# A change to a kernel

A Trainium2 kernel in Tile. Each change is traced through the code before it is run; then its result is given, and at the end why.

## The inputs

From the reference program:

~~~python
D_MODEL = 1024
BATCH = 1
SEQ = 512
DEPTH = 2
EPS = 1e-6
GM_WIDTH = 512
GM_GROUPS = 4
GM_GROUP_DIM = GM_WIDTH // GM_GROUPS
GM_CHUNK = 128
SSM_INNER = 1024
SSM_HEAD_DIM = 64
SSM_HEADS = SSM_INNER // SSM_HEAD_DIM
SSM_GROUPS = 2
SSM_STATE = 128
SSM_CONV = 4
SSM_CONV_DIM = SSM_INNER + 2 * SSM_GROUPS * SSM_STATE
SSM_CHUNK = 128
DA_HEADS = 4
DA_HEAD_DIM = 64
DA_V_DIM = 2 * DA_HEAD_DIM
DA_QK_WIDTH = DA_HEADS * 2 * DA_HEAD_DIM
DA_WIDTH = DA_HEADS * DA_V_DIM
ROPE_DIM = DA_HEAD_DIM // 4
ROPE_THETA = 500000.0
Q_BLOCK = 128
N_BRANCH = 3
IN_SIZES = (GM_WIDTH, GM_WIDTH, SSM_INNER, SSM_CONV_DIM, SSM_HEADS, DA_QK_WIDTH, DA_QK_WIDTH, DA_WIDTH, N_BRANCH * D_MODEL)
IN_DIM = sum(IN_SIZES)
FFN_DIM = 2816
FFN_CONV = 3
GROUP_WIDTH = D_MODEL // 2
D_MIX = 3 * GROUP_WIDTH
BLOCK = 128
RMS_EPS = 1e-6
NEG_INF = -1e30
MLA_HEADS = 8
MLA_NOPE_DIM = 64
MLA_ROPE_DIM = 32
MLA_QK_DIM = MLA_NOPE_DIM + MLA_ROPE_DIM
MLA_V_DIM = 64
MLA_Q_LORA = 256
MLA_KV_LORA = 128
def setup_inputs(seed=0):
    out = dict(first_inputs(seed))
    for name, value in second_inputs(seed + 1).items():
        if name != "x":
            out[name + "_2"] = value
    return out
def setup_inputs(seed=0):
    import zlib
    import numpy as np
    out = dict(_drawn_inputs(seed))
    spreads = {}
    factors = {'gm_v_norm_g': 3.641,
     'ssm_conv_b': 2.909,
     'da_lambda': 5.764,
     'ffn_conv_b': 2.833,
     'norm_g_2': 4.779,
     'mla_q_a_norm_2': 25.238,
     'mla_kv_a_norm_2': 27.442,
     'mla_q_norm_2': 24.798,
     'mla_k_norm_2': 25.443,
     'swa_q_norm_2': 39.779,
     'swa_k_norm_2': 39.856,
     'swa_sinks_2': 62.272}
    for name, (base, spread) in spreads.items():
        noise = np.random.default_rng([zlib.crc32(name.encode()), seed]).standard_normal(out[name].shape)
        drawn = base * np.exp(spread * noise) if base else spread * noise
        out[name] = jnp.asarray(drawn.astype(out[name].dtype))
    for name, factor in factors.items():
        out[name] = (out[name] * factor).astype(out[name].dtype)
    return out
~~~

## The kernel

This version passes the check below. Parts that the changes do not touch are left out, as marked.

~~~python
import heapq
import math
from contextlib import ExitStack
import numpy as np
import concourse.bass as bass
import concourse.tile as tile
from concourse import mybir
from concourse._compat import with_exitstack
F32 = mybir.dt.float32
F32R = mybir.dt.float32r
I32 = mybir.dt.int32
AF = mybir.ActivationFunctionType
ALU = mybir.AluOpType
AX = mybir.AxisListType
PSUM = bass.MemoryType.PSUM
P = 128
T = 512
NT = T // P
D = 1024
KD = D // P
EPS = 1e-6
NSLOT = 68
NPM = 4
GM = 512
SSM = 1024
NH = 16
HD = 64
FFN = 2816
KF = FFN // P
C_U, C_V, C_Z, C_XBC, C_DT, C_GATE = 0, 512, 1024, 2048, 3584, 5136
MH, MQ = 8, 96
MSCALE = MQ ** -0.5
# ... lines 33 to 42 left out
    def rope(inv):
        ang = (pos[:, None] * inv[None, :]).astype(f).astype(np.float64)
        c, s = np.cos(ang).astype(f), np.sin(ang).astype(f)
        r = np.stack([c, s, -s], axis=0).reshape(3, NT, P, inv.size)
        return np.ascontiguousarray(r.transpose(2, 1, 0, 3)).reshape(P, -1)
# ... lines 48 to 57 left out
def columns(v):
    return v.reshape(-1, P, *v.shape[1:]).swapaxes(0, 1).reshape(P, -1)
def rows(v):
    return np.broadcast_to(v.reshape(1, -1), (P, v.size))
PACK = {
# ... lines 63 to 75 left out
PACKED = {src for items in PACK.values() for _, src, _, _ in items}
def lay_out(inputs):
    data = {n: np.ascontiguousarray(inputs[n]) for n in _INS if n not in PACKED}
    for key, items in PACK.items():
        data[key] = np.ascontiguousarray(np.stack(
            [np.concatenate([f(inputs[src][l]) for _, src, f, _ in items], axis=1) for l in range(2)]))
    kvb = data["mla_w_kvb_2"]
    data["mla_w_kvb_2"] = np.ascontiguousarray(kvb.reshape(*kvb.shape[:2], 8, 2, 64).swapaxes(2, 3).reshape(kvb.shape))
    data.update(shape_consts())
    return data
class _Eng:
    def __init__(self, rec, key, real):
        self.rec, self.key, self.real = rec, key, real
    def __getattr__(self, name):
        return lambda *args, **kw: self.rec.record(self.key, self.real, name, args, kw)
class Op:
    __slots__ = ("seq", "prio", "eng", "fn", "cost", "lat", "bufs", "succ", "cnt", "ready", "start", "dma", "table")
class Order:
    HOP = 170.0
    TABLES = {AF.Gelu_apprx_tanh: 0, AF.Silu: 1, AF.Exp: 2}
    HOPS = {("pe", "act"): 197.0, ("pe", "dve"): 196.0, ("act", "dve"): 150.0, ("dve", "act"): 130.0,
            ("act", "pe"): 270.0, ("dve", "pe"): 285.0}
    FREED = {"pe": 197.0, "act": 270.0, "dve": 285.0}
    SAME = {"dve": 127.0, "act": 153.0}
    def __init__(self, nc):
        self.nc = nc
        self.ops, self.hist, self.caps, self.rows = [], {}, {}, {}
        self.bonus = 0
        self.tensor = _Eng(self, "pe", nc.tensor)
        self.vector = _Eng(self, "dve", nc.vector)
        self.scalar = _Eng(self, "act", nc.scalar)
        self.gpsimd = _Eng(self, "pool", nc.gpsimd)
        self.sync = _Eng(self, "sp", nc.sync)
    def note(self, ap, tag, cap, row):
        name = ap.tensor.name
        self.caps[name] = (tag, cap)
        self.rows[name] = row
        return ap
    def span(self, ap):
        row = self.rows[ap.tensor.name]
        lo = ap.offset % row
        return lo, lo + 1 + sum((n - 1) * abs(st) for st, n in list(ap.ap)[1:])
    @staticmethod
    def free(ap):
        n = 1
        for d in ap.shape[1:]:
            n *= d
        return n
    def cost(self, key, name, out, ins, kw):
# ... lines 125 to 128 left out
        if key == "pe":
# ... lines 130 to 133 left out
            return 2 * max(n / 1.2 + 2.5, 109.0)
        aps = sum(1 for k in ("scale", "bias", "scalar", "scalar1", "scalar2") if isinstance(kw.get(k), bass.AP))
        if key == "act":
            return 0.833 * n + (52 if psum else 93) + 93 * aps + (93 if kw.get("accum_out") is not None else 0)
# ... lines 138 to 142 left out
        fast = name in ("tensor_copy", "tensor_scalar", "tensor_scalar_mul", "tensor_scalar_add", "tensor_single_scalar")
        return (0.52 if fast and not psum and not two else 1.04) * n + 68 + 61 * min(aps, 1)
    def record(self, key, real, name, args, kw):
        after = kw.pop("after", None)
# ... lines 147 to 191 left out
    def hop(self, op, s, kind):
        if op.dma is not None:
            return self.HOP
        if op.eng == s.eng:
            return self.SAME.get(op.eng, 0.0) if kind else 0.0
        return self.HOPS.get((op.eng, s.eng), self.HOP)
# ... lines 198 to 331 left out
    KEEP = ("pe", "dve", "act", "pool", "sp")
    def issue(self, tc):
        edge = mybir.DependencyInfo(mybir.DependencyClass.NoSync, mybir.DependencyReason.DATA)
        last = {}
        for op in self.schedule():
            f, args, kw = op.fn
            ins = f(*args, **kw).ins
            if op.eng in self.KEEP and op.eng in last:
                tc.add_manual_dep(ins, last[op.eng], edge, reason="order")
            last[op.eng] = ins.name
class Kern:
    def __init__(self, ctx, tc, a):
# ... lines 344 to 346 left out
        self.cp = e(tc.tile_pool(name="cp", bufs=1))
        self.wp = e(tc.tile_pool(name="wp", bufs=1))
        self.heap = e(tc.tile_pool(name="heap", bufs=NSLOT))
        self.sp = e(tc.tile_pool(name="sp", bufs=1))
        self.dp = e(tc.tile_pool(name="dp", bufs=2, space=bass.MemoryType.DRAM))
        self.pm = e(tc.tile_pool(name="pm", bufs=NPM, space=PSUM))
        self.px = e(tc.tile_pool(name="px", bufs=8 - NPM, space=PSUM))
        self.n = 0
        w = a["cst"].shape[1]
        self.ident = self.tile(self.cp, [P, P], F32, "ident", "ident", 1)
# ... lines 357 to 359 left out
        self.cst = c = self.tile(self.cp, [P, w], F32, "cst", "cst", 1)
# ... lines 361 to 364 left out
        self.ones_r = self.tile(self.cp, [P, P], F32R, "ones_r", "ones_r", 1)
# ... lines 366 to 368 left out
    def tile(self, pool, shape, dt, name, tag, cap):
        self.n += 1
        t = pool.tile(shape, dt, name=f"{name}_{self.n}", tag=tag, bufs=cap)
        row = 1
        for d in shape[1:]:
            row *= d
        return self.nc.note(t, tag, cap, row)
    def slot(self, name, shape=None, dt=F32):
        return self.tile(self.heap, shape or [P, T], dt, name, "s", NSLOT)
    def small(self, name, n, dt=F32):
        if n <= 16:
            return self.tile(self.sp, [P, n], dt, name, "m16", 64)
        return self.tile(self.sp, [P, n], dt, name, "m64", 24)
    def param(self, name, n):
        return self.tile(self.cp, [P, n], F32, name, name, 1)
    def pmain(self):
        return self.tile(self.pm, [P, T], F32, "pm", "pm", NPM)
    def pmix(self):
        return self.tile(self.px, [P, T], F32, "px", "px", 8 - NPM)
    def pack(self, key, l, eng=None):
        items = PACK[key]
        t = self.param(key, sum(i[3] for i in items))
        (eng or self.nc.gpsimd).dma_start(out=t, in_=self.a[key][l])
        q, o = {}, 0
        for nm, _, _, n in items:
            q[nm] = t[:, o:o + n]
            o += n
        return q
# ... lines 397 to 410 left out
    def split(self, src, name, hi_eng="s"):
        nc = self.nc
        sh = [src.shape[0], src.shape[-1]]
        h = self.slot(name + "h", sh, F32R)
        l = self.slot(name + "l", sh, F32R)
        if hi_eng == "s":
            nc.scalar.copy(out=h, in_=src)
        else:
            nc.vector.tensor_copy(out=h, in_=src)
        nc.vector.tensor_sub(out=l, in0=src, in1=h.bitcast(F32))
        return h, l
    def split_scaled(self, src, scale, name):
        nc = self.nc
        h, l = self.slot(name + "h", dt=F32R), self.slot(name + "l", dt=F32R)
        nc.scalar.activation(out=h, in_=src, func=AF.Copy, scale=scale)
        nc.vector.scalar_tensor_tensor(out=l, in0=src, scalar=scale, in1=h.bitcast(F32), op0=ALU.mult, op1=ALU.subtract)
        return h, l
    def wload(self, w, k0, nk, cols, bonus=1000000):
# ... lines 429 to 431 left out
        wr = self.tile(self.wp, [P, nk, n], F32, "wr", "wr", 4)
# ... lines 433 to 437 left out
        wh = self.tile(self.wp, [P, nk, n], F32R, "wh", "wh", 3)
        wl = self.tile(self.wp, [P, nk, n], F32R, "wl", "wl", 3)
# ... lines 440 to 443 left out
    def mm3(self, ps, ah, al, bh, bl, first, last):
        mm = self.nc.tensor.matmul
        mm(ps, ah, bh, start=first, stop=False)
        mm(ps, ah, bl, start=False, stop=False)
        return mm(ps, al, bh, start=False, stop=last)
    def evict(self, f, j, ps):
        nc = self.nc
        keep, nc.bonus = nc.bonus, 1000000
        f(j, ps)
        nc.bonus = keep
    def fm(self, w, cols, xs, evict, pre=None):
        K = len(xs)
        nt = sum(c[1] for c in cols) // P
        ps = [self.pmix() if self.alt else self.pmain() for _ in range(nt)]
        for k0 in range(0, K, 2):
            wh, wl = self.wload(w, k0, 2, cols)
            for j in range(nt):
                s = slice(j * P, (j + 1) * P)
                for kk in range(2):
                    k = k0 + kk
                    op = self.mm3(ps[j], wh[:, kk, s], wl[:, kk, s], xs[k][0], xs[k][1], k == 0, k == K - 1)
                if k0 + 2 == K:
                    self.evict(evict, j, ps[j])
            if k0 == 0 and pre is not None:
                pre(op)
    def tm(self, w, c0, n, xs, evict, pre=None):
        K = len(xs)
        ps = [self.pmain() for _ in range(NT)]
        for k0 in range(0, K, 2):
            if self.early is not None:
                pair, self.early = [(wh[:, 0, :], wl[:, 0, :]) for wh, wl in self.early], None
            else:
                wh, wl = self.wload(w, k0, 2, [(c0, n)])
                pair = [(wh[:, kk, :], wl[:, kk, :]) for kk in range(2)]
            for t in range(NT):
                s = slice(t * P, (t + 1) * P)
                for kk in range(2):
                    k = k0 + kk
                    op = self.mm3(ps[t][:, :n], xs[k][0][:, s], xs[k][1][:, s], *pair[kk],
                                  k == 0, k == K - 1)
                if k0 + 2 == K:
                    self.evict(evict, t, ps[t])
            if k0 == 0 and pre is not None:
                pre(op)
    def sumsq(self, x):
        nc = self.nc
        if self.ssq is None:
            self.ssq = self.slot("ssq")
            nc.scalar.activation(out=self.ssq, in_=x, func=AF.Square)
        else:
            t = self.slot("sq")
            nc.scalar.activation(out=t, in_=x, func=AF.Square)
            nc.vector.tensor_add(out=self.ssq, in0=self.ssq, in1=t)
    def norm(self, x, gain, spill=True):
# ... lines 498 to 513 left out
        for part, first in ((rh, True), (rl, False)):
            dg = self.slot("dg", [P, NT, P], F32R)
            nc.vector.tensor_tensor(out=dg, in0=self.ident.unsqueeze(1).to_broadcast([P, NT, P]),
                                    in1=part.bitcast(F32).unsqueeze(2).to_broadcast([P, NT, P]), op=ALU.mult)
            nc.tensor.matmul(pb, self.ones_r, dg.rearrange("p t s -> p (t s)"), start=first, stop=not first)
        rb = self.slot("rb")
        nc.scalar.copy(out=rb, in_=pb)
        if spill:
            d = self.tile(self.dp, [P, KD, T], F32, "xd", "xd", 2)
# ... lines 523 to 525 left out
        def scaled():
            out = []
            for k in range(KD):
                h = self.slot("h")
                nc.vector.scalar_tensor_tensor(out=h, in0=x[k], scalar=gain[:, k:k + 1], in1=rb, op0=ALU.mult, op1=ALU.mult)
                out.append(self.split(h, "h"))
            return out
        return raw, r, rb, scaled
    def residual(self, w, xs):
        nc = self.nc
        new = [None] * KD
        for half in range(2):
            xr = []
            def pre(op, half=half, xr=xr):
                nc.bonus = 2000000
                for j in range(4):
                    x = self.slot("xr")
                    nc.sync.dma_start(out=x, in_=self.xd[:, half * 4 + j, :], after=op)
                    xr.append(x)
                nc.bonus = 0
            def f(j, ps, half=half, xr=xr):
                nc.vector.tensor_add(out=xr[j], in0=ps, in1=xr[j])
                self.sumsq(xr[j])
                new[half * 4 + j] = xr[j]
            self.fm(w, [(half * 512, 512)], xs, f, pre)
        return new
    def transpose_to(self, tiles, f0, fn=P):
        nc = self.nc
        ps = self.pmix()
        for t in range(NT):
            nc.tensor.transpose(ps[:fn, t * P:(t + 1) * P], tiles[t][:, f0:f0 + fn], self.ident)
        return ps
    def heads_evict(self, ps, nh, hd, gain, dst, ms, r=None, rs=None):
        nc = self.nc
        p3 = ps.rearrange("p (h d) -> p h d", d=hd)
        sq = self.slot("hsq", [P, nh * hd])
        nc.scalar.activation(out=sq, in_=ps, func=AF.Square, scale=hd ** -0.5 if rs is None else rs)
        nc.vector.tensor_reduce(out=ms, in_=sq.rearrange("p (h d) -> p h d", d=hd), axis=AX.X, op=ALU.add)
        g = gain.unsqueeze(1).to_broadcast([P, nh, hd])
        if r is None:
            nc.vector.tensor_tensor(out=dst, in0=p3, in1=g, op=ALU.mult)
        else:
            nc.vector.scalar_tensor_tensor(out=dst, in0=p3, scalar=r, in1=g, op0=ALU.mult, op1=ALU.mult)
    def rope(self, x, nh, half, tab, tok):
        nc = self.nc
        c, s, ns = (tab[:, tok, j, :] for j in range(3))
        x4 = x.rearrange("p h (c f) -> p h c f", c=2)
        A = self.slot("ra", [P, nh, 2, half])
        B = self.slot("rb", [P, nh, 2, half])
        nc.vector.tensor_tensor(out=A, in0=x4, in1=c.unsqueeze(1).unsqueeze(1).to_broadcast([P, nh, 2, half]), op=ALU.mult)
        nc.vector.tensor_tensor(out=B[:, :, 0, :], in0=x4[:, :, 1, :], in1=ns.unsqueeze(1).to_broadcast([P, nh, half]), op=ALU.mult)
        nc.vector.tensor_tensor(out=B[:, :, 1, :], in0=x4[:, :, 0, :], in1=s.unsqueeze(1).to_broadcast([P, nh, half]), op=ALU.mult)
        nc.vector.tensor_tensor(out=x4, in0=A, in1=B, op=ALU.add)
    def softmax_block(self, ps, bias, scale, init, mn, ssum, n):
        nc = self.nc
        p = self.slot("p", [P, n])
        nc.vector.tensor_tensor_reduce(out=p, in0=ps, in1=bias, scale=-scale, scalar=init,
                                       op0=ALU.add, op1=ALU.min, accum_out=mn)
        nc.scalar.activation(out=p, in_=p, func=AF.Exp, bias=mn, scale=-1.0, accum_out=ssum)
        return p
    def transpose_p(self, p, nb, eng):
        nc = self.nc
        ps = self.pmix()
        for b in range(nb):
            nc.tensor.transpose(ps[:, b * P:(b + 1) * P], p[:, b * P:(b + 1) * P], self.ident)
        pt = self.slot("pt", [P, nb * P])
        if eng == "s":
            nc.scalar.copy(out=pt, in_=ps[:, :nb * P])
        else:
            nc.vector.tensor_copy(out=pt, in_=ps[:, :nb * P])
        return pt
    def load_params1(self, l):
        nc = self.nc
        q = self.pn if l == 0 else self.pack("pn", l)
        q.update(self.pack("pa", l, nc.sync if l == 0 else None))
        q.update(self.pack("pb", l, nc.sync if l == 0 else None))
        lam_init = 0.8 - 0.6 * math.exp(-0.3 * l)
        d2 = self.small("d2", 2)
        tmp = self.slot("lamt", [P, 64])
        for j in range(2):
            nc.vector.scalar_tensor_tensor(out=tmp, in0=q["lam"][:, 128 * j:128 * j + 64], scalar=1.0,
                                           in1=q["lam"][:, 128 * j + 64:128 * j + 128],
                                           op0=ALU.mult, op1=ALU.mult, accum_out=d2[:, j:j + 1])
        nc.scalar.activation(out=d2, in_=d2, func=AF.Exp)
        q["nlam"] = self.param("nlam", 1)
        nc.vector.tensor_sub(out=q["nlam"], in0=d2[:, 1:2], in1=d2[:, 0:1])
        nc.vector.tensor_scalar_add(out=q["nlam"], in0=q["nlam"], scalar1=-lam_init)
        q["nega"] = self.param("nega", NH)
        nc.scalar.activation(out=q["nega"], in_=q["alog"], func=AF.Exp)
        nc.vector.tensor_scalar_mul(out=q["nega"], in0=q["nega"], scalar1=-1.0)
        q["slg2"] = self.param("slg2", 128)
        nc.vector.tensor_scalar_mul(out=q["slg2"], in0=q["slg"], scalar1=1.0 - lam_init)
        q["wt"] = self.param("wt", 512)
        nc.vector.tensor_tensor(out=q["wt"].rearrange("p (g t) -> p g t", g=4), in0=q["ws"].rearrange("p (g t) -> p g t", g=4),
                                in1=self.tri.unsqueeze(1).to_broadcast([P, 4, P]), op=ALU.mult)
        return q
    def gm_mix(self, q, u, v):
        nc = self.nc
        ms = self.small("gms", NT)
        for t in range(NT):
            sq = self.slot("gsq")
            nc.scalar.activation(out=sq, in_=v[t], func=AF.Square, scale=GM ** -0.5, accum_out=ms[:, t:t + 1])
        nc.vector.tensor_scalar_add(out=ms, in0=ms, scalar1=EPS)
        r = self.rsqrt(ms, NT)
        for t in range(NT):
            nc.vector.scalar_tensor_tensor(out=v[t], in0=v[t], scalar=r[:, t:t + 1], in1=q["vg"],
                                           op0=ALU.mult, op1=ALU.mult)
        y = []
        for g in range(4):
            s = slice(g * P, (g + 1) * P)
            ps = self.pmix()
            for t in range(NT):
                nc.tensor.matmul(ps[:, t * P:(t + 1) * P], v[t][:, s], q["wt"][:, s], start=True, stop=True)
            m = self.slot("gmm")
            nc.vector.tensor_tensor(out=m.rearrange("p (t s) -> p t s", t=NT), in0=ps.rearrange("p (t s) -> p t s", t=NT),
                                    in1=q["bs"][:, s].unsqueeze(1).to_broadcast([P, NT, P]), op=ALU.add)
            nc.vector.tensor_mul(out=u[g], in0=m, in1=u[g])
            y.append(u[g])
        return y
    def split_t(self, tiles, nf, name):
        return [self.split(self.transpose_to(tiles(f), (f % 4) * P), name) for f in range(nf)]
    def dt_prep(self, q, dtr):
        nc = self.nc
        n = NT * NH
        v = nc.vector
        x = self.small("dtx", n)
        v.tensor_tensor(out=x.rearrange("p (t h) -> p t h", t=NT), in0=dtr.rearrange("p (t h) -> p t h", t=NT),
                        in1=q["dtb"].unsqueeze(1).to_broadcast([P, NT, NH]), op=ALU.add)
        e = self.small("dte", n)
        nc.scalar.activation(out=e, in_=x, func=AF.Abs)
        nc.scalar.activation(out=e, in_=e, func=AF.Exp, scale=-1.0)
        d = self.small("dtd", n)
        v.tensor_scalar_add(out=d, in0=e, scalar1=2.0)
        v.reciprocal(out=d, in_=d)
        z = self.small("dtz", n)
        v.tensor_mul(out=z, in0=e, in1=d)
        z2 = self.small("dtz2", n)
        v.tensor_mul(out=z2, in0=z, in1=z)
        pl = self.small("dtp", n)
        ks = [1.0 / 17, 1.0 / 15, 1.0 / 13, 1.0 / 11, 1.0 / 9, 1.0 / 7, 1.0 / 5, 1.0 / 3]
        v.tensor_scalar_mul(out=pl, in0=z2, scalar1=ks[0])
        for kf in ks[1:]:
            v.scalar_tensor_tensor(out=pl, in0=pl, scalar=kf, in1=z2, op0=ALU.add, op1=ALU.mult)
        v.scalar_tensor_tensor(out=pl, in0=pl, scalar=1.0, in1=z, op0=ALU.add, op1=ALU.mult)
        v.tensor_scalar_max(out=x, in0=x, scalar1=0.0)
        dt = self.small("dt", n)
        v.scalar_tensor_tensor(out=dt, in0=pl, scalar=2.0, in1=x, op0=ALU.mult, op1=ALU.add)
        da = self.small("da", n)
        v.tensor_tensor(out=da.rearrange("p (t h) -> p t h", t=NT), in0=dt.rearrange("p (t h) -> p t h", t=NT),
                        in1=q["nega"].unsqueeze(1).to_broadcast([P, NT, NH]), op=ALU.mult)
        return dt, da
    def ssd(self, q, xbc, dtr):
        nc = self.nc
        dt, da = self.dt_prep(q, dtr)
        n = NT * NH
        ps = self.pmix()
        for j, m in enumerate((self.tri, self.strict, self.ones)):
            nc.tensor.matmul(ps[:, j * n:(j + 1) * n], m, da, start=True, stop=True)
        exs = self.slot("sex", [P, 3 * n])
        nc.scalar.activation(out=exs, in_=ps[:, 0:3 * n], func=AF.Exp)
        acum = self.small("acum", n)
        nc.vector.tensor_copy(out=acum, in_=ps[:, 0:n])
        pr = self.pmix()
        nc.tensor.transpose(pr[0:n, 0:P], acum, self.ident)
        arow = self.slot("arow", [P, P])
        nc.scalar.copy(out=arow[0:n, :], in_=pr[0:n, 0:P])
        ad = self.tile(self.dp, [n, P], F32, "ad", "ad", 2)
        nc.gpsimd.dma_start(out=ad, in_=arow[0:n, :])
        bt, ct = xbc[8:10], xbc[10:12]
        prev = [None, None]
        ys = []
        v8 = lambda ap: ap.rearrange("p (h d) -> p h d", d=HD)
        b8 = lambda ap: ap.unsqueeze(2).to_broadcast([P, 8, HD])
        for c in range(NT):
            cs = slice(c * P, (c + 1) * P)
            dtc = dt[:, c * NH:(c + 1) * NH]
            ex = lambda kind, h0, c=c: exs[:, kind * NT * NH + c * NH + h0:kind * NT * NH + c * NH + h0 + 8]
            ps = self.pmix()
            for g in range(2):
                nc.tensor.matmul(ps[:, g * P:(g + 1) * P], bt[g][:, cs], ct[g][:, cs], start=True, stop=True)
            cbm = self.slot("cbm", [P, 2, P])
            nc.vector.tensor_tensor(out=cbm, in0=ps[:, 0:256].rearrange("p (g t) -> p g t", g=2),
                                    in1=self.tri.unsqueeze(1).to_broadcast([P, 2, P]), op=ALU.mult)
            xs, xd, bk = [], [], None
            for hf in range(2):
                pt = self.pmix()
                for j in range(4):
                    nc.tensor.transpose(pt[:, j * P:(j + 1) * P], xbc[hf * 4 + j][:, cs], self.ident)
                x1 = self.slot("xs")
                nc.scalar.copy(out=x1, in_=pt)
                x2 = self.slot("xd")
                nc.vector.tensor_tensor(out=v8(x2), in0=v8(pt), in1=b8(dtc[:, hf * 8:hf * 8 + 8]), op=ALU.mult)
                xs.append(x1)
                xd.append(x2)
            if c < NT - 1:
                pt = self.pmix()
                for g in range(2):
                    nc.tensor.transpose(pt[:, g * P:(g + 1) * P], bt[g][:, cs], self.ident)
                bk = self.slot("bk", [P, 2, P])
                nc.scalar.copy(out=bk, in_=pt[:, 0:256])
            yh = []
            for hf in range(2):
                ms_ = []
                for hq in range(2):
                    h0 = c * NH + hf * 8 + hq * 4
                    m = self.slot("m", [P, 4, P])
                    nc.gpsimd.dma_start(out=m, in_=ad[h0:h0 + 4, :].rearrange("h t -> (h t)").partition_broadcast(P))
                    for hh in range(4):
                        nc.vector.tensor_scalar(out=m[:, hh, :], in0=m[:, hh, :], scalar1=acum[:, h0 + hh:h0 + hh + 1], scalar2=0.0,
                                                op0=ALU.subtract, op1=ALU.min)
                    nc.scalar.activation(out=m, in_=m, func=AF.Exp)
                    nc.vector.tensor_tensor(out=m, in0=m, in1=cbm[:, hf, :].unsqueeze(1).to_broadcast([P, 4, P]), op=ALU.mult)
                    ms_.append(m)
                pd = self.pmix()
                for hh in range(8):
                    nc.tensor.matmul(pd[:, hh * HD:(hh + 1) * HD], ms_[hh // 4][:, hh % 4, :], xd[hf][:, hh * HD:(hh + 1) * HD],
                                     start=True, stop=True)
                y = self.slot("y")
                nc.vector.tensor_tensor(out=v8(y), in0=v8(xs[hf]), in1=b8(q["dsk"][:, hf * 8:hf * 8 + 8]), op=ALU.mult)
                nc.vector.tensor_add(out=y, in0=y, in1=pd)
                if c > 0:
                    po = self.pmix()
                    nc.tensor.matmul(po, ct[hf][:, cs], prev[hf], start=True, stop=True)
                    yo = self.slot("yo")
                    nc.vector.tensor_tensor(out=v8(yo), in0=v8(po), in1=b8(ex(0, hf * 8)), op=ALU.mult)
                    nc.vector.tensor_add(out=y, in0=y, in1=yo)
                yh.append(y)
                if c < NT - 1:
                    xe = self.slot("xe")
                    nc.vector.tensor_tensor(out=v8(xe), in0=v8(xd[hf]), in1=b8(ex(1, hf * 8)), op=ALU.mult)
                    pst = self.pmix()
                    nc.tensor.matmul(pst, bk[:, hf, :], xe, start=True, stop=True)
                    np_ = self.slot("prev")
                    if c == 0:
                        nc.scalar.copy(out=np_, in_=pst)
                    else:
                        nc.vector.tensor_tensor(out=v8(np_), in0=v8(prev[hf]), in1=b8(ex(2, hf * 8)), op=ALU.mult)
                        nc.vector.tensor_add(out=np_, in0=np_, in1=pst)
                    prev[hf] = np_
            ys.append(yh)
        return ys
    def stack_k(self, ps, rows, name):
        nc = self.nc
        other = slice(64 - rows.start, 128 - rows.start)
        h, l = self.slot(name + "h", dt=F32R), self.slot(name + "l", dt=F32R)
        nc.scalar.copy(out=h[rows, :], in_=ps[rows, :])
        nc.vector.tensor_sub(out=l[rows, :], in0=ps[rows, :], in1=h[rows, :].bitcast(F32))
        nc.gpsimd.dma_start(out=h[other, :], in_=h[rows, :])
        nc.gpsimd.dma_start(out=l[other, :], in_=l[rows, :])
        return h, l
    def stack_q(self, ps, rows, name):
        nc = self.nc
        other = slice(64 - rows.start, 128 - rows.start)
        t = self.slot(name, dt=F32R)
        nc.scalar.copy(out=t[rows, :], in_=ps[rows, :])
        nc.vector.tensor_sub(out=t[other, :], in0=ps[rows, :], in1=t[rows, :].bitcast(F32))
        return t
    HALVES = (slice(0, 64), slice(64, 128))
    def scores(self, ps, q, k):
        nc = self.nc
        nc.tensor.matmul(ps, q, k[0], start=True, stop=False)
        nc.tensor.matmul(ps, q, k[1], start=False, stop=True)
    def qk_norm(self, raw, ms):
        nc = self.nc
        nc.vector.tensor_scalar_add(out=ms, in0=ms, scalar1=EPS)
        r = self.rsqrt(ms, NT * 8)
        for t in range(NT):
            r3 = raw[t].rearrange("p (h d) -> p h d", d=HD)
            nc.vector.tensor_tensor(out=r3, in0=r3,
                                    in1=r[:, t * 8:(t + 1) * 8].unsqueeze(2).to_broadcast([P, 8, HD]), op=ALU.mult)
            self.rope(r3[:, :, 0:16], 8, 8, self.rope1, t)
    def da_attn(self, q, qr, kr, v):
        nc = self.nc
        yc = [self.slot("yc") for _ in range(NT)]
        for h in range(4):
            hs = slice(h * P, (h + 1) * P)
            kt, qt = [[f(ps, rows, "qk") for rows in self.HALVES]
                      for f, ps in ((self.stack_k, self.transpose_to(kr, h * P)), (self.stack_q, self.transpose_to(qr, h * P)))]
            for i in range(NT):
                n = (i + 1) * P
                mn = self.small("mn", 2)
                ss = self.small("ss", 2)
                pr = []
                for m in range(2):
                    ps = self.pmix()
                    self.scores(ps[:, :n], qt[m][:, i * P:(i + 1) * P], [k[:, 0:n] for k in kt[m]])
                    pr.append(self.softmax_block(ps[:, :n], self.mask[:, T - n:], HD ** -0.5, 3.0e38,
                                                 mn[:, m:m + 1], ss[:, m:m + 1], n))
                rr = self.small("rr", 2)
                nc.vector.reciprocal(out=rr, in_=ss)
                cf = self.small("cf", 1)
                nc.vector.scalar_tensor_tensor(out=cf, in0=rr[:, 1:2], scalar=q["nlam"], in1=ss[:, 0:1],
                                               op0=ALU.mult, op1=ALU.mult)
                nc.vector.scalar_tensor_tensor(out=pr[0], in0=pr[1], scalar=cf, in1=pr[0], op0=ALU.mult, op1=ALU.add)
                pt = self.transpose_p(pr[0], i + 1, "s")
                po = self.pmix()
                for b in range(i + 1):
                    nc.tensor.matmul(po[:, 0:P], pt[:, b * P:(b + 1) * P], v[b][:, hs],
                                     start=(b == 0), stop=(b == i))
                nc.scalar.activation(out=yc[i][:, hs], in_=po[:, 0:P], func=AF.Copy, scale=rr[:, 0:1])
        for o in yc:
            ms = self.small("oms", 4)
            sq = self.slot("osq")
            nc.scalar.activation(out=sq, in_=o, func=AF.Square, scale=128 ** -0.5)
            nc.vector.tensor_reduce(out=ms, in_=sq.rearrange("p (h d) -> p h d", d=P), axis=AX.X, op=ALU.add)
            nc.vector.tensor_scalar_add(out=ms, in0=ms, scalar1=EPS)
            r = self.rsqrt(ms, 4)
            o3 = o.rearrange("p (h d) -> p h d", d=P)
            for h in range(4):
                nc.vector.scalar_tensor_tensor(out=o3[:, h, :], in0=o3[:, h, :], scalar=r[:, h:h + 1], in1=q["slg2"],
                                               op0=ALU.mult, op1=ALU.mult)
        return yc
    def layer1(self, l, x):
        nc, a = self.nc, self.a
        q = self.load_params1(l)
        w = a["w_in"][l]
        hg, r, rb, scaled = self.norm(x, q["ang"])
        u, v = [None] * NT, [None] * NT
        def ev_gelu(dst):
            def f(t, ps):
                dst[t] = self.slot("gel")
                nc.scalar.activation(out=dst[t], in_=ps, func=AF.Gelu_apprx_tanh, scale=r[:, t:t + 1])
            return f
        def ev_u(j, ps):
            u[j] = self.slot("gel")
            nc.vector.tensor_mul(out=u[j], in0=ps, in1=rb)
            nc.scalar.activation(out=u[j], in_=u[j], func=AF.Gelu_apprx_tanh)
        self.tm(w, C_V, 512, hg, ev_gelu(v))
        self.fm(w, [(C_U, 512)], hg, ev_u)
        h = scaled()
        u = self.gm_mix(q, u, v)
        xbc = [None] * 12
        def ev_xbc(j0):
            def f(j, ps):
                c = j0 + j
                acc = self.slot("xbc")
                nc.scalar.activation(out=acc, in_=ps, func=AF.Identity, bias=q["cb"][:, c:c + 1], scale=q["cw"][:, 4 * c + 3:4 * c + 4])
                for s in range(1, 4):
                    nc.vector.scalar_tensor_tensor(out=acc[:, s:], in0=ps[:, :T - s], scalar=q["cw"][:, 4 * c + 3 - s:4 * c + 4 - s],
                                                   in1=acc[:, s:], op0=ALU.mult, op1=ALU.add)
                nc.scalar.activation(out=acc, in_=acc, func=AF.Silu)
                xbc[c] = acc
            return f
        for j in range(3):
            self.fm(w, [(C_XBC + j * 512, 512)], h, ev_xbc(j * 4))
        qr, kr, vv = [[None] * NT for _ in range(3)]
        msq, msk = self.small("msq", NT * 8), self.small("msk", NT * 8)
        dtr = self.small("dtr", NT * NH)
        e3 = lambda ap: ap.rearrange("p (h d) -> p h d", d=HD)
        def ev0(t, ps):
            nc.scalar.copy(out=dtr[:, t * NH:(t + 1) * NH], in_=ps[:, 0:16])
            qr[t] = self.slot("qr")
            kr[t] = self.slot("kr")
            vv[t] = self.slot("vv")
            self.heads_evict(ps[:, 16:400], 6, HD, q["qg"], e3(qr[t][:, 0:384]), msq[:, t * 8:t * 8 + 6])
        def ev1(t, ps):
            self.heads_evict(ps[:, 0:128], 2, HD, q["qg"], e3(qr[t][:, 384:512]), msq[:, t * 8 + 6:t * 8 + 8])
            self.heads_evict(ps[:, 128:384], 4, HD, q["kg"], e3(kr[t][:, 0:256]), msk[:, t * 8:t * 8 + 4])
        def ev2(t, ps):
            self.heads_evict(ps[:, 0:256], 4, HD, q["kg"], e3(kr[t][:, 256:512]), msk[:, t * 8 + 4:t * 8 + 8])
            nc.scalar.copy(out=vv[t][:, 0:128], in_=ps[:, 256:384])
        def ev3(t, ps):
            nc.scalar.copy(out=vv[t][:, 128:512], in_=ps[:, 0:384])
        self.tm(w, C_DT, 400, h, ev0)
        ys = self.ssd(q, xbc, dtr)
        self.tm(w, C_DT + 400, 384, h, ev1)
        self.tm(w, C_DT + 784, 384, h, ev2)
        self.tm(w, C_DT + 1168, 384, h, ev3)
        self.qk_norm(qr, msq)
        self.qk_norm(kr, msk)
        yc = self.da_attn(q, qr, kr, vv)
        msz = self.small("msz", 2 * NT)
        def ev_z(hf):
            def f(t, ps):
                y = ys[t][hf]
                s = self.slot("zs")
                nc.scalar.activation(out=s, in_=ps, func=AF.Tanh, scale=0.5)
                nc.vector.scalar_tensor_tensor(out=s, in0=s, scalar=1.0, in1=ps, op0=ALU.add, op1=ALU.mult)
                nc.vector.scalar_tensor_tensor(out=y, in0=y, scalar=0.5, in1=s, op0=ALU.mult, op1=ALU.mult)
                nc.scalar.activation(out=s, in_=y, func=AF.Square, scale=SSM ** -0.5, accum_out=msz[:, hf * NT + t:hf * NT + t + 1])
            return f
        for hf in range(2):
            self.tm(w, C_Z + hf * 512, 512, h, ev_z(hf))
        ms = self.small("yms", NT)
        nc.vector.scalar_tensor_tensor(out=ms, in0=msz[:, 0:NT], scalar=EPS, in1=msz[:, NT:2 * NT], op0=ALU.add, op1=ALU.add)
        ry = self.rsqrt(ms, NT)
        for t in range(NT):
            for hf in range(2):
                y = ys[t][hf]
                nc.vector.scalar_tensor_tensor(out=y, in0=y, scalar=ry[:, t:t + 1], in1=q["sng"][:, hf * 512:(hf + 1) * 512],
                                               op0=ALU.mult, op1=ALU.mult)
        merged = [None] * KD
        def gates(i, hf, sg):
            def f(j, ps):
                s = self.slot("sg")
                nc.scalar.activation(out=s, in_=ps, func=AF.Tanh, scale=0.5)
                sg[hf * 4 + j] = s
            self.fm(w, [(C_GATE + i * 1024 + hf * 512, 512)], h, f)
        def branch(wb, hf, sg, ys, first):
            def f(j, ps):
                m = hf * 4 + j
                if first:
                    merged[m] = self.slot("mg")
                    nc.vector.scalar_tensor_tensor(out=merged[m], in0=sg[m], scalar=1.0, in1=ps, op0=ALU.add, op1=ALU.mult)
                else:
                    nc.vector.scalar_tensor_tensor(out=sg[m], in0=sg[m], scalar=1.0, in1=ps, op0=ALU.add, op1=ALU.mult)
                    nc.vector.tensor_add(out=merged[m], in0=merged[m], in1=sg[m])
            self.fm(wb, [(hf * 512, 512)], ys, f)
        sg = [None] * KD
        ya = [self.split(x, "ya") for x in u]
        for hf in range(2):
            gates(0, hf, sg)
            branch(a["w_branch_a"][l], hf, sg, ya, True)
        sg = [None] * KD
        gates(1, 0, sg)
        yb = self.split_t(lambda f: [ys[c][f // 4] for c in range(NT)], 8, "yb")
        gates(1, 1, sg)
        for hf in range(2):
            branch(a["w_branch_b"][l], hf, sg, yb, False)
        sg = [None] * KD
        gates(2, 0, sg)
        ycs = self.split_t(lambda f: yc, 4, "yc")
        gates(2, 1, sg)
        for hf in range(2):
            branch(a["w_branch_c"][l], hf, sg, ycs, False)
        mg = [self.split_scaled(merged[k], 0.5, "mg") for k in range(KD)]
        x = self.residual(a["w_out"][l], mg)
        hg, r, rb, scaled = self.norm(x, q["fng"])
        act = []
        w = a["ffn_w_up"][l]
        cur = hg
        for j0 in range(0, KF, 2):
            gt = [None, None]
            def f(j, ps, j0=j0, gt=gt, late=cur is hg):
                c = j0 + j if j < 2 else KF + j0 + j - 2
                if late:
                    t = self.slot("upl")
                    nc.vector.tensor_mul(out=t, in0=ps, in1=rb)
                    ps = t
                acc = self.slot("up")
                nc.scalar.activation(out=acc, in_=ps, func=AF.Identity, bias=q["fcb"][:, c:c + 1], scale=q["fcw"][:, 3 * c + 2:3 * c + 3])
                for s in range(1, 3):
                    nc.vector.scalar_tensor_tensor(out=acc[:, s:], in0=ps[:, :T - s], scalar=q["fcw"][:, 3 * c + 2 - s:3 * c + 3 - s],
                                                   in1=acc[:, s:], op0=ALU.mult, op1=ALU.add)
                if j < 2:
                    nc.scalar.activation(out=acc, in_=acc, func=AF.Silu)
                    gt[j] = acc
                else:
                    nc.vector.tensor_mul(out=acc, in0=acc, in1=gt[j - 2])
                    act.append(self.split(acc, "act"))
            self.alt = j0 % 4 == 2
            self.fm(w, [(j0 * P, 256), (FFN + j0 * P, 256)], cur, f)
            self.alt = False
            if cur is hg:
                cur = scaled()
        return self.residual(a["ffn_w_down"][l], act)
    def load_params2(self, l):
        a, nc = self.a, self.nc
        q = self.pack("pc", l, nc.sync if l == 0 else None)
        q["cwh"] = self.param("cwh", 12)
        nc.vector.tensor_scalar_mul(out=q["cwh"], in0=q["cw2"], scalar1=0.5)
        q["nsnk"] = self.param("nsnk", 8)
        nc.vector.tensor_scalar_mul(out=q["nsnk"], in0=q["snk"], scalar1=-1.0)
        q["sqg8"] = self.param("sqg8", HD)
        nc.vector.tensor_scalar_mul(out=q["sqg8"], in0=q["sqg"], scalar1=HD ** -0.5)
        q["ab"] = []
        return q
    def load_bias(self, q, op):
        for j in range(4):
            ab = self.slot("ab", [P, 2, 256])
            self.nc.gpsimd.dma_start(out=ab, in_=self.a["alibi"][:, j * 512:(j + 1) * 512].rearrange("p (h k) -> p h k", h=2), after=op)
            q["ab"].append(ab)
    def load_mla(self, q, l, op):
        def piece(w, k, c0, n):
            x = self.slot("mw", [P, n])
            self.nc.gpsimd.dma_start(out=x, in_=w[k * P:(k + 1) * P, c0:c0 + n], after=op)
            return self.split(x, "mw")
        kvb, qb = self.a["mla_w_kvb_2"][l], self.a["mla_w_qb_2"][l]
        q["kvb"] = [piece(kvb, 0, c * 512, 512) for c in range(2)]
        q["qb"] = [[piece(qb, k, hf * 384, 384) for k in range(2)] for hf in range(2)]
    def mla_proj(self, q, l, raw, msl):
# ... lines 1007 to 1029 left out
        for t in range(NT):
# ... lines 1031 to 1037 left out
            sq = self.slot("ksq")
            nc.scalar.activation(out=sq, in_=pk, func=AF.Square, scale=MQ ** -0.5)
            nc.vector.tensor_reduce(out=msk[:, t * 8:(t + 1) * 8], in_=sq.rearrange("p (h d) -> p h d", d=64), axis=AX.X, op=ALU.add)
            nc.vector.tensor_scalar(out=msk[:, t * 8:(t + 1) * 8], in0=msk[:, t * 8:(t + 1) * 8], scalar1=krs[:, t:t + 1],
                                    scalar2=EPS, op0=ALU.add, op1=ALU.add)
            for hf in range(2):
                k4 = self.slot("k4", [P, 4, MQ])
                nc.vector.tensor_tensor(out=k4[:, :, 0:64], in0=pk[:, hf * 256:(hf + 1) * 256].rearrange("p (h d) -> p h d", d=64),
                                        in1=q["mkg"][:, 0:64].unsqueeze(1).to_broadcast([P, 4, 64]), op=ALU.mult)
                nc.vector.tensor_copy(out=k4[:, :, 64:96], in_=krr[t][:, 0:1, :].to_broadcast([P, 4, 32]))
                kr[t][hf] = k4
        for hf in range(2):
# ... lines 1050 to 1060 left out
        for hf in range(2):
            for x, r, isq in ((kr, rk, False), (qr, rq, True)):
                for t in range(NT):
                    o = t * 8 + hf * 4
                    nc.vector.tensor_tensor(out=x[t][hf], in0=x[t][hf], in1=r[:, o:o + 4].unsqueeze(2).to_broadcast([P, 4, MQ]), op=ALU.mult)
                    if isq:
                        self.rope(x[t][hf][:, :, 64:96], 4, 16, self.rope2, t)
        return qr, kr, vv
    def mla_attn(self, q, qr, kr, vv, gs, rx):
# ... lines 1070 to 1072 left out
        for hf in range(2):
            parts, first = [], []
            for x in (qr, kr):
                first.append(self.slot("mqf"))
                parts.append([])
                for j in range(4):
                    ps = self.transpose_to([x[t][hf].rearrange("p h d -> p (h d)") for t in range(NT)], j * MQ, MQ)
                    nc.scalar.copy(out=first[-1][0:MQ, j * P:(j + 1) * P], in_=ps[0:MQ, 0:P])
                    hi, lo = self.slot("mqh", dt=F32R)[0:MQ, :], self.slot("mql", dt=F32R)[0:MQ, :]
                    nc.scalar.copy(out=hi, in_=ps[0:MQ, :])
                    nc.vector.tensor_sub(out=lo, in0=ps[0:MQ, :], in1=hi.bitcast(F32))
# ... lines 1084 to 1107 left out
    def finish_heads(self, o, ss, rx, gs):
        nc = self.nc
        rr = self.small("frr", 8)
        nc.vector.reciprocal(out=rr, in_=ss)
        nc.vector.tensor_scalar(out=rr, in0=rr, scalar1=rx, scalar2=0.5, op0=ALU.mult, op1=ALU.mult)
        o3 = o.rearrange("p (h d) -> p h d", d=64)
        nc.vector.tensor_tensor(out=o3, in0=o3, in1=rr.unsqueeze(2).to_broadcast([P, 8, 64]), op=ALU.mult)
        nc.vector.tensor_mul(out=o, in0=o, in1=gs)
    def swa_norm(self, q, sraw, sk, msq, msk):
# ... lines 1117 to 1122 left out
        for t in range(NT):
            s3 = sraw[t].rearrange("p (j s d) -> p s j d", s=2, d=HD)
            nc.vector.tensor_tensor(out=s3, in0=s3, in1=rq[:, t * 8:(t + 1) * 8].rearrange("p (s j) -> p s j", s=2).unsqueeze(3).to_broadcast([P, 2, 4, HD]), op=ALU.mult)
            k3 = sk[t][:, 0:128].rearrange("p (s d) -> p s d", d=HD)
            nc.vector.tensor_tensor(out=k3, in0=k3, in1=rk[:, t * 2:(t + 1) * 2].unsqueeze(2).to_broadcast([P, 2, HD]), op=ALU.mult)
        ps = self.transpose_to(sk, 0)
        kt = [self.stack_k(ps, rows, "skt") for rows in self.HALVES]
# ... lines 1130 to 1133 left out
    def swa_attn(self, q, qt, kt, sk, gs, rx):
        nc = self.nc
        y = []
        for i in range(NT):
# ... lines 1138 to 1173 left out
            nc.vector.tensor_add(out=e, in0=q["snk"], in1=mn)
            nc.scalar.activation(out=e, in_=e, func=AF.Exp)
            nc.vector.tensor_add(out=ss, in0=ss, in1=e)
            self.finish_heads(o, ss, rx[:, i:i + 1], gs[i])
            y.append(o)
        return y
    def layer2(self, l, x, out=None):
# ... lines 1181 to 1189 left out
        def ev_a(t, ps):
            raw[t] = self.slot("lraw", [P, 416])
            sq = self.slot("lsq", [P, 384])
            nc.vector.tensor_scalar(out=raw[t], in0=ps[:, 0:416], scalar1=r[:, t:t + 1], scalar2=None, op0=ALU.mult)
            nc.scalar.activation(out=sq[:, 0:256], in_=raw[t][:, 0:256], func=AF.Square, scale=1.0 / 16, accum_out=msl[:, 2 * t:2 * t + 1])
            nc.scalar.activation(out=sq[:, 256:384], in_=raw[t][:, 256:384], func=AF.Square, scale=128 ** -0.5, accum_out=msl[:, 2 * t + 1:2 * t + 2])
        self.tm(w, C2_A, 416, hg, ev_a, lambda op: self.load_mla(q, l, op))
        mqt, mkt, mv = self.mla_proj(q, l, raw, msl)
# ... lines 1198 to 1200 left out
        def ev_s0(t, ps):
            sraw[t] = self.slot("sraw")
            d4 = sraw[t].rearrange("p (j s d) -> p s j d", s=2, d=HD)
            rt, r8t = r[:, t:t + 1], r8[:, t:t + 1]
            self.heads_evict(ps[:, 0:256], 4, HD, q["sqg8"], d4[:, 0, :, :], msq[:, t * 8:t * 8 + 4], rt, r8t)
            self.heads_evict(ps[:, 256:384], 2, HD, q["sqg8"], d4[:, 1, 0:2, :], msq[:, t * 8 + 4:t * 8 + 6], rt, r8t)
        def ev_s1(t, ps):
            sk[t] = self.slot("sk", [P, 256])
            d4 = sraw[t].rearrange("p (j s d) -> p s j d", s=2, d=HD)
            rt, r8t = r[:, t:t + 1], r8[:, t:t + 1]
            self.heads_evict(ps[:, 0:128], 2, HD, q["sqg8"], d4[:, 1, 2:4, :], msq[:, t * 8 + 6:t * 8 + 8], rt, r8t)
            self.heads_evict(ps[:, 128:256], 2, HD, q["skg"], e3(sk[t][:, 0:128]), msk[:, t * 2:t * 2 + 2], rt, r8t)
            nc.scalar.activation(out=sk[t][:, 128:256], in_=ps[:, 256:384], func=AF.Copy, scale=rt)
        self.tm(w, C2_S, 384, hg, ev_s0, lambda op: self.load_bias(q, op))
        self.tm(w, C2_S + 384, 384, hg, ev_s1)
        sqt, skt = self.swa_norm(q, sraw, sk, msq, msk)
        def ev_gate(dst):
            def f(t, ps):
                s = self.slot("gs")
                nc.scalar.activation(out=s, in_=ps, func=AF.Tanh, scale=r2[:, t:t + 1])
                nc.vector.scalar_tensor_tensor(out=s, in0=s, scalar=1.0, in1=ps, op0=ALU.add, op1=ALU.mult)
                dst[t] = s
            return f
# ... lines 1224 to 1232 left out
        def ev_ch(j, ps):
            u[j] = self.slot("cu")
            nc.scalar.copy(out=u[j], in_=ps)
        def ev_cc(j, ps):
            nc.vector.tensor_tensor(out=u[j], in0=ps, in1=u[j], op=ALU.mult)
            nc.vector.tensor_mul(out=u[j], in0=u[j], in1=rb2)
            yc[j] = self.slot("cy")
            cw = lambda s: q["cwh"][:, 4 * s + j:4 * s + j + 1]
            nc.scalar.activation(out=yc[j], in_=u[j], func=AF.Copy, scale=cw(2))
            for s in range(1, 3):
                nc.vector.scalar_tensor_tensor(out=yc[j][:, s:], in0=u[j][:, :T - s], scalar=cw(2 - s),
                                               in1=yc[j][:, s:], op0=ALU.mult, op1=ALU.add)
        def ev_cb(j, ps):
            nc.vector.tensor_tensor(out=yc[j], in0=ps, in1=yc[j], op=ALU.mult)
            nc.vector.tensor_mul(out=yc[j], in0=yc[j], in1=rb)
        ysp = [None] * 12
        def ev_gc(j, ps):
            z, t = self.slot("gcz"), self.slot("gct")
            nc.vector.tensor_mul(out=z, in0=ps, in1=rb)
            nc.scalar.activation(out=t, in_=z, func=AF.Tanh, scale=0.5)
            nc.vector.scalar_tensor_tensor(out=t, in0=t, scalar=1.0, in1=z, op0=ALU.add, op1=ALU.mult)
            nc.vector.tensor_tensor(out=yc[j], in0=yc[j], in1=t, op=ALU.mult)
            ysp[4 + j] = self.split(yc[j], "yv")
        for c0, ev in ((C2_CH, ev_ch), (C2_CC, ev_cc), (C2_CB, ev_cb), (C2_GC, ev_gc)):
            self.fm(w, [(c0, 512)], hg, ev)
        ysp[8:12] = self.split_t(lambda f: yswa, 4, "ys")
        ysp[0:4] = self.split_t(lambda f: ymla, 4, "ym")
        order = [4, 5, 6, 7, 0, 1, 2, 3, 8, 9, 10, 11]
# ... lines 1261 to 1264 left out
        for hf in range(2):
            xt = []
            def pre(op, hf=hf, xt=xt):
                xr = [self.slot("xr") for _ in range(4)]
                for j in range(4):
                    nc.sync.dma_start(out=xr[j], in_=self.xd[:, hf * 4 + j, :], after=op)
                for t in range(NT):
                    ps = self.pmix()
                    for j in range(4):
                        nc.tensor.transpose(ps[:, j * P:(j + 1) * P], xr[j][:, t * P:(t + 1) * P], self.ident)
                    s = self.slot("xt")
                    nc.scalar.copy(out=s, in_=ps)
                    xt.append(s)
            def f(t, ps, hf=hf, xt=xt):
                nc.vector.tensor_add(out=xt[t], in0=ps, in1=xt[t])
                nc.sync.dma_start(out=out[t * P:(t + 1) * P, hf * 512:(hf + 1) * 512], in_=xt[t])
# ... lines 1281 to 1286 left out
        for hf in range(2):
# ... lines 1288 to 1311 left out
    def __init__(self, w, order):
        self.w, self.order = w, order
    def __getitem__(self, idx):
        r, c = idx
        k = self.order[r.start // P]
        return self.w[k * P:k * P + (r.stop - r.start), c]
# ... lines 1318 to 1333 left out
_INS = ['x', 'attn_norm_g', 'w_in', 'gm_v_norm_g', 'gm_w_s', 'gm_b_s', 'ssm_conv_w', 'ssm_conv_b', 'ssm_dt_bias',
# ... lines 1335 to 1338 left out
_OUTS = [((1, 512, 1024), 'float32')]
def kernel(**inputs):
# ... lines 1341 to 1348 left out
    for name, arr in data.items():
        arrays[f"in_{name}_dram"] = arr
        args.append(nc.dram_tensor(f"in_{name}_dram", arr.shape, _mybir.dt.from_np(arr.dtype), kind="ExternalInput").ap())
    shape, dtype = _OUTS[0]
    out = nc.dram_tensor("out_0_dram", shape, _mybir.dt.from_np(_np.dtype(dtype)), kind="ExternalOutput").ap()
# ... lines 1354 to 1358 left out
~~~

## The check

Each version is built for the chip and then run in the instruction-level simulator with its race detector on. The run must end, and the outputs must be finite and agree with the reference within bounds. A version can fail by a data race, a semaphore race, a deadlock, NaN or inf, wrong values, a read of memory that it has not written, or a refusal by the build. The simulator fills memory that was never written with NaN and refuses most reads of bytes that still belong to an earlier tile. Tile gives a tile its slot at its first write; tiles of one tag take their slots in the order in which the code first writes them, while other ready work may be reordered; a deadlock over slots is found when the kernel is built.

## Change 1, to the kernel above

~~~diff
--- before.py
+++ after.py
@@ -689,6 +689,8 @@
         nc.tensor.transpose(pr[0:n, 0:P], acum, self.ident)
         arow = self.slot("arow", [P, P])
         nc.scalar.copy(out=arow[0:n, :], in_=pr[0:n, 0:P])
+        ncum = self.small("ncum", n)
+        nc.vector.tensor_scalar_mul(out=ncum, in0=acum, scalar1=-1.0)
         ad = self.tile(self.dp, [n, P], F32, "ad", "ad", 2)
         nc.gpsimd.dma_start(out=ad, in_=arow[0:n, :])
         bt, ct = xbc[8:10], xbc[10:12]
@@ -731,10 +733,9 @@
                     m = self.slot("m", [P, 4, P])
                     nc.gpsimd.dma_start(out=m, in_=ad[h0:h0 + 4, :].rearrange("h t -> (h t)").partition_broadcast(P))
                     for hh in range(4):
-                        nc.vector.tensor_scalar(out=m[:, hh, :], in0=m[:, hh, :], scalar1=acum[:, h0 + hh:h0 + hh + 1], scalar2=0.0,
-                                                op0=ALU.subtract, op1=ALU.min)
-                    nc.scalar.activation(out=m, in_=m, func=AF.Exp)
-                    nc.vector.tensor_tensor(out=m, in0=m, in1=cbm[:, hf, :].unsqueeze(1).to_broadcast([P, 4, P]), op=ALU.mult)
+                        nc.scalar.activation(out=m[:, hh, :], in_=m[:, hh, :], func=AF.Exp, bias=ncum[:, h0 + hh:h0 + hh + 1])
+                    nc.vector.scalar_tensor_tensor(out=m, in0=m, scalar=1.0, in1=cbm[:, hf, :].unsqueeze(1).to_broadcast([P, 4, P]),
+                                                   op0=ALU.min, op1=ALU.mult)
                     ms_.append(m)
                 pd = self.pmix()
                 for hh in range(8):
~~~

### Trace

1. Hunk by hunk.
 - Hunk 1, in `ssd`: a new small tile `ncum`, [128, 64] F32, tag "m64" (24 buffers), written by a Vector `tensor_scalar_mul` of `acum` by -1.
 - Hunk 2, in the c/hf/hq loop: four Vector `tensor_scalar` (subtract, then min 0) and one whole-tile Exp become four Scalar Exp with `bias=ncum[...]`, one per [128,128] quarter of `m`; the mask multiply becomes `scalar_tensor_tensor` with min 1.0, then mult by `cbm`.

2. Operand legality. `ncum[:, h0+hh:h0+hh+1]` is [P,1] in SBUF. The Trainium skill's ScalarE page gives `func(scale*in+bias)` with a per-partition pointer bias, so the form is legal. The `scalar_tensor_tensor` has an immediate 1.0, in0 `m` [P,4,P] and a broadcast in1 [P,4,P]; other lines use a broadcast in1 in the same shape. Both SBUF inputs start at partition 0, so one quadrant. Legal.

3. Who writes `ncum`? `n = NT*NH = 64`, so `small` takes tag "m64" (n > 16). It is written once from `acum`, which `tensor_copy` fills from `ps[:, 0:n]` over 128 partitions. Indices: h0 = c*16 + hf*8 + hq*4; first 0, middle (c=2, hf=0, hq=1) 36, last 48+8+4 = 60 plus hh 3 = 63. In bounds.

4. Slots of "m64": does one more tile close a cycle? In layer 1 the tiles before it are msq and msk (32 columns each), dtr, then dtx, dte, dtd, dtz, dtz2, dtp, dt, da, acum: 12. `ncum` is the 13th of 24. A later reuse waits only on older tiles; after `ssd`, the m64 tiles of this layer come from the `rsqrt` calls of `qk_norm` with 32 columns. Live across them are msq, msk and `ncum`. `ncum` last read is in chunk 3, which depends on no later m64 tile. So no wait points forward. The pool was already sized for 24 slots of the tag, so its space is unchanged.

5. Order among engines: the DMA writes `m`, then Scalar rewrites each quarter in place, then Vector reads all of `m`. Tile tracks these RAW edges and inserts semaphores. Does the recorder see the new reads? `record` is left out in part, but `cost` lists "bias" as an AP keyword, and `bias=mn` already appears in the softmax; `ncum` is registered through `note`. `tensor_scalar_mul` with out, in0 and scalar1 appears elsewhere too.

6. Arithmetic. Before: exp(min(a_t - a_s, 0)) * cbm. After: min(exp(a_t - a_s), 1) * cbm. In reals exp is monotone, so the two agree. The question is overflow: for t < s, a_t - a_s is positive, since da = dt * nega and nega = -exp(alog) is negative, making acum decreasing. If the sum over a chunk passes about 88.7, exp gives +inf on an entry with t < s.

7. How large? Per chunk the span is the sum over up to 127 positions of dt*exp(alog). dt = softplus(dtr + dtb). With exp(alog) up to say 16 and dt around 0.1, the span is about 200; with dt 0.7 more. The inputs for alog are not printed, but an overflow is plausible. If exp yields +inf, then min(inf, 1.0) = 1.0 before the mult by cbm; cbm is finite and zero there by `self.tri`. So the product is 0, not NaN. The final value is right even under overflow.

8. Does the check reject inf on the way? The stated requirement is that outputs be finite, while the outcome list speaks of NaN or inf "in an output or on the way". A simulator check on each instruction's write would stop at the Exp. The printed text of the check says the outputs must be finite; never-written memory is NaN-filled. No printed line states that an intermediate inf is refused. The old min before Exp kept values at most 1; the changed one allows inf in `m`, which is the riskiest point. On the chip, the ScalarE page gives exp saturating special results, +inf to +inf, and no NaN from a finite large input.

9. Precision. Exp(in + bias) uses one rounding of the fused add; a_t - a_s was one rounded subtraction. Negation is exact, so the arguments match. For t = s the argument is 0 and exp may come out a little above 1; min clamps it to 1. Fine.

10. Nearby: `xd`, `pd` and `y` are untouched; slot "s" counts do not change; `acum` still has its transpose reader. `nc.scalar` issuing four Exps uses the same table set.

11. Weighing: races, slots, legality and indices close. What stays open is an overflow of the unclamped Exp, whose line `op0=ALU.min, op1=ALU.mult` turns inf into 1 before the masked zero. If the simulator objects to an inf on the way, the failure is E; alog and dt_bias are unseen. The spans plausibly pass 88, making that objection the one real route to failure. The forecast is a pass, with E as the runner-up.

Verdict before the run: it passes the check (chance of passing: 62 in 100).

### Result

The version produced NaN or inf.

~~~text
NonfiniteError: dt.float32@m_277_351_set:[[512, 128], [1, 128]]_acted has 2166 nonfinite elements, 13.22021484375%
~~~

## Trying a fix

Steps 7 and 8 found it: the unclamped Exp overflows where t < s. `_acted` with [[512, 128], [1, 128]] is one 128-column quarter of `m`; 2166 of 16384 is 13.22%. The clamp must precede Exp: min(a_t, a_s) - a_s does so in one whole-tile operation.

~~~diff
--- before.py
+++ after.py
@@ -733,4 +733,5 @@
                     m = self.slot("m", [P, 4, P])
                     nc.gpsimd.dma_start(out=m, in_=ad[h0:h0 + 4, :].rearrange("h t -> (h t)").partition_broadcast(P))
+                    nc.vector.tensor_tensor(out=m, in0=m, in1=acum[:, h0:h0 + 4].unsqueeze(2).to_broadcast([P, 4, P]), op=ALU.min)
                     for hh in range(4):
                         nc.scalar.activation(out=m[:, hh, :], in_=m[:, hh, :], func=AF.Exp, bias=ncum[:, h0 + hh:h0 + hh + 1])
~~~

After the clamp each entry of `m` is at most its partition's `acum` value, so adding `ncum` gives an argument of at most zero and Exp stays finite. Live entries keep the original arithmetic. No tile is added, and the broadcast has the form already used for `dtc`. The added reader of `acum` is tracked like the others. The remaining risk lies in the left-out scheduling code meeting a slightly different order. A pass is expected. Chance of passing: 92 in 100.

The patched version passed the check.

The run confirms that the one whole-tile `min` before the four Exps cures the fault; the patched version was not run on a chip. The biased Exps and `ncum` stay. Given up is part of the change: a Vector instruction stands again between the DMA into `m` and the Exps. The patched version was not run without the later `op0=ALU.min`; the kernel before the change, which clamps ahead of Exp, passes without it.

## Why change 1 failed

The rule comes from the message: the simulator rejects a nonfinite result of an activation itself, so a `min` in a later Vector instruction comes too late, even for entries that `cbm` masks to zero. Before the change, the `tensor_scalar` with `op1=ALU.min` kept every argument of Exp at or below zero.

On a chip, +inf would meet `min` with 1.0 and then a zero, so the arithmetic suggests a right result; not run. The Trainium skill's page on ScalarE activation tables evaluates a finite x' at or above the high threshold by the table's high saturation cubic, so Exp's output there depends on table data not printed here and stays unclear.

The trace in hindsight. Step 8 went wrong. It asked the right question, "Does the check reject inf on the way?", and answered that "No printed line states that an intermediate inf is refused". The check prints "NaN or inf" as a failure of its own, and the step itself quoted "in an output or on the way", then set it aside in favour of the sentence about outputs.

Step 8 also cites the ScalarE page for "no NaN from a finite large input"; the special results there are for ±0, NaN and ±Inf of x', so they do not settle a large finite input. Step 11 ranked E as runner-up, so the cause was found but under-weighed. Step 4 is wrong in a detail: its list of live tiles, "msq, msk and `ncum`", omits `dt`, which `dtc` still reads in chunk 3; the failure does not turn on it.

To carry over. When a clamp moves from before an Exp to after it, bound the raw argument over all elements, masked ones included, and treat an inf in the intermediate as a failure of this check even if a later min would remove it.
